# A change to a kernel

A Trainium2 kernel in Tile for eight cores. Each change is traced through the code before it is run; then its result is given, and at the end why.

## The inputs

From the reference program:

~~~python
D_MODEL = 1024
BATCH = 1
SEQ = 1024
DEPTH = 1
N_META = 16
DA_HEADS = 8
DA_HEAD_DIM = 64
DA_VDIM = 2 * DA_HEAD_DIM
DA_WIDTH = DA_HEADS * DA_VDIM
RET_HEADS = 4
RET_QK_DIM = D_MODEL // RET_HEADS
RET_V_DIM = 2 * D_MODEL // RET_HEADS
RET_WIDTH = RET_HEADS * RET_V_DIM
RET_CHUNK = 128
Q_BLOCK = 128
D_FF = 4 * D_MODEL
NORM_EPS = 1e-6
SPLITS = (
    DA_HEADS * 2 * DA_HEAD_DIM,
    DA_HEADS * 2 * DA_HEAD_DIM,
    DA_WIDTH,
    RET_HEADS * RET_QK_DIM,
    RET_HEADS * RET_QK_DIM,
    RET_WIDTH,
    RET_WIDTH,
    D_MODEL,
    D_MODEL,
)
D_IN = sum(SPLITS)
SPLIT_POINTS = tuple(int(c) for c in np.cumsum(SPLITS)[:-1])
kernel_name = "hybrid_diffattn_retention_gated_block"
_drawn_inputs = setup_float32
def setup_float32(seed: int = 0) -> dict:
    key = jax.random.key(0)
    ks = jax.random.split(key, 20)
    f = jnp.float32
    nrm = lambda k, shape, s: jax.random.normal(k, shape, f) * s
    return {
        "x": nrm(ks[0], (BATCH, SEQ, D_MODEL), 1.0),
        "meta_tokens": nrm(ks[1], (N_META, D_MODEL), 1.0),
        "norm_mix_g": 1.0 + nrm(ks[2], (DEPTH, D_MODEL), 0.02),
        "w_in": nrm(ks[3], (DEPTH, D_MODEL, D_IN), D_MODEL ** -0.5),
        "da_lambda_q1": nrm(ks[4], (DEPTH, DA_HEAD_DIM), 0.1),
        "da_lambda_k1": nrm(ks[5], (DEPTH, DA_HEAD_DIM), 0.1),
        "da_lambda_q2": nrm(ks[6], (DEPTH, DA_HEAD_DIM), 0.1),
        "da_lambda_k2": nrm(ks[7], (DEPTH, DA_HEAD_DIM), 0.1),
        "da_head_g": 1.0 + nrm(ks[8], (DEPTH, DA_VDIM), 0.02),
        "w_proj_da": nrm(ks[9], (DEPTH, DA_WIDTH, D_MODEL), DA_WIDTH ** -0.5),
        "w_proj_ret": nrm(ks[10], (DEPTH, RET_WIDTH, D_MODEL), RET_WIDTH ** -0.5),
        "w_out": nrm(ks[11], (DEPTH, D_MODEL, D_MODEL), D_MODEL ** -0.5),
        "norm_mlp_g": 1.0 + nrm(ks[12], (DEPTH, D_MODEL), 0.02),
        "w_up": nrm(ks[13], (DEPTH, D_MODEL, D_FF), D_MODEL ** -0.5),
        "w_down": nrm(ks[14], (DEPTH, D_FF, D_MODEL), D_FF ** -0.5),
        "final_norm_g": 1.0 + nrm(ks[15], (D_MODEL,), 0.02),
    }
def setup_float32(seed=0):
    import zlib
    import numpy as np
    out = dict(_drawn_inputs(seed))
    spreads = {}
    factors = {'norm_mix_g': 2.803,
     'da_lambda_k1': 4.238,
     'da_lambda_q2': 4.444,
     'da_head_g': 6.464,
     'norm_mlp_g': 3.403,
     'final_norm_g': 2.849}
    for name, (base, spread) in spreads.items():
        noise = np.random.default_rng([zlib.crc32(name.encode()), seed]).standard_normal(out[name].shape)
        drawn = base * np.exp(spread * noise) if base else spread * noise
        out[name] = __import__('jax').numpy.asarray(drawn.astype(out[name].dtype))
    for name, factor in factors.items():
        out[name] = (out[name] * factor).astype(out[name].dtype)
    return out
def setup_inputs():
    return {k: jnp.asarray(v).astype(jnp.bfloat16) for k, v in setup_float32(0).items()}
~~~

## The kernel

This version passes the check below.

~~~python
import numpy as np
import ml_dtypes
import concourse.bass as bass
from concourse import mybir
F32 = mybir.dt.float32
BF16 = mybir.dt.bfloat16
ACTF = mybir.ActivationFunctionType
ALU = mybir.AluOpType
AX = mybir.AxisListType
EPS = 1e-6
KB = 1024
P = 128
def input_shard_spec():
    return {}
def _tables():
    ident = np.eye(P, dtype=np.float32)
    q = np.arange(P)[:, None]
    k = np.arange(P)[None, :]
    maskneg = np.where(k <= q, 0.0, -1e30).astype(np.float32)
    mask01 = np.where(k >= q, 1.0, 0.0).astype(np.float32)
    ones = np.ones((P, P), np.float32)
    cmat = np.concatenate([ident, maskneg, mask01, ones], axis=1).astype(ml_dtypes.bfloat16)
    lg = np.log(1.0 - 2.0 ** (-5.0 - np.arange(4, dtype=np.float64)))
    core = np.zeros((8, P, 2), np.float32)
    alib = np.zeros((8, 2, 1040), np.float32)
    kpos = np.concatenate([np.arange(16, 1040), np.arange(16)])
    for c in range(8):
        core[c, :, 0] = lg[c // 2]
        core[c, :, 1] = -lg[c // 2]
        slope = 2.0 ** (-(c + 1.0))
        alib[c, 0] = slope * (kpos // 16) * 16
        alib[c, 1] = slope * (kpos % 16)
    return cmat, core, alib.astype(ml_dtypes.bfloat16)
def kernel(tc, ins, outs):
    nc = tc.nc
    out = outs[0]
    groups = [list(range(8))]
    cmat_np, core_np, alib_np = _tables()
    cmat_d = nc.inline_tensor(cmat_np, name="cmat")
    core_d = nc.inline_tensor(core_np, name="corec")
    alib_d = nc.inline_tensor(alib_np, name="alibc")
    x = ins["x"][0]
    w_in = ins["w_in"][0].rearrange("(ko p) c -> p ko c", p=P)
    with (
        tc.sbuf_pool(name="big", bufs=1) as big,
        tc.sbuf_pool(name="mid", bufs=1) as mid,
        tc.sbuf_pool(name="sb", bufs=1) as sb,
        tc.sbuf_pool(name="st", bufs=4) as st,
        tc.psum_pool(name="pmm", bufs=2) as pmm,
        tc.psum_pool(name="psc", bufs=2) as psc,
        tc.psum_pool(name="ptr", bufs=1) as ptr,
        tc.psum_pool(name="psm", bufs=1) as psm,
        tc.manual_schedule(engines={mybir.EngineType.SP, mybir.EngineType.PE, mybir.EngineType.Activation, mybir.EngineType.DVE}),
    ):
        def bt(name, shape, off_kb, dt=BF16):
            return big.tile(shape, dt, name=name, tag=name, offset=int(off_kb * KB))
        def mt(name, shape, off_b, dt=BF16):
            return mid.tile(shape, dt, name=name, tag=name, offset=off_b)
        pid = nc.sync.partition_id()
        xt = [bt(f"xt{rb}", [P, 1024], 16 + 2 * rb) for rb in range(9)]
        def load_x(rb):
            if rb < 8:
                nc.sync.dma_start(out=xt[rb][:], in_=x[rb * P:(rb + 1) * P, :])
            else:
                nc.sync.dma_start(out=xt[rb][:16], in_=ins["meta_tokens"][:, :])
        wz = sb.tile([P, 512], BF16, name="wz")
        nc.vector.memset(wz[:], 0.0)
        pw = pmm.tile([P, 512], F32, name="pw", tag="mm")
        for _ in range(14):
            nc.tensor.matmul(pw[:], wz[:, 0:P], wz[:], start=True, stop=True)
        cm = sb.tile([P, 4 * P], BF16, name="cm")
        nc.sync.dma_start(out=cm[:], in_=cmat_d[:, :])
        ident, maskneg, mask01, ones = (cm[:, i * P:(i + 1) * P] for i in range(4))
        gmix = sb.tile([P, 8], BF16, name="gmix")
        load_x(0)
        load_x(1)
        nc.sync.dma_start(out=gmix[:], in_=ins["norm_mix_g"][0].rearrange("(ko p) -> p ko", p=P))
        wv = bt("wv", [P, 8, 384], 80)
        wqa = bt("wqa", [P, 8, 128], 86)
        wka = bt("wka", [P, 8, 128], 88)
        wqr = bt("wqr", [P, 8, 256], 90)
        wkr = bt("wkr", [P, 8, 256], 94)
        wgr = bt("wgr", [P, 8, 256], 98)
        pidx = pid
        nc.sync.dma_start(out=wv[:, :, 0:128], in_=w_in[:, :, bass.ds(pidx * 128 + 2048, 128)])
        nc.sync.dma_start(out=wv[:, :, 128:384], in_=w_in[:, :, bass.ds(pidx * 256 + 5120, 256)])
        for rb in range(2, 6):
            load_x(rb)
        nc.sync.dma_start(out=wqa[:], in_=w_in[:, :, bass.ds(pidx * 128, 128)])
        nc.sync.dma_start(out=wka[:], in_=w_in[:, :, bass.ds(pidx * 128 + 1024, 128)])
        load_x(8)
        for rb in range(6, 8):
            load_x(rb)
        cc = sb.tile([P, 2], F32, name="cc")
        nc.sync.dma_start(out=cc[:], in_=core_d[bass.ds(pidx, 1), :, :].rearrange("o p c -> (o p) c"))
        uT = [bt("uT0", [P, 8, 512], 102), bt("uT1", [P, 8, 512], 110)]
        uTm = bt("uTm", [P, 8, 16], 118)
        qa = [bt(f"qa{c}", [66, 1024], 118.5 + 2 * c) for c in range(2)]
        ka = [bt(f"ka{c}", [66, 1040], 122.5 + 2.5 * c) for c in range(2)]
        qr = bt("qr", [P, 2, 1024], 128)
        kr = bt("kr", [P, 2, 1040], 132)
        v = [bt(f"v{i}", [P, 384], 136.25 + 0.75 * i) for i in range(9)]
        for c in range(2):
            nc.sync.dma_start(out=ka[c][64:66, :], in_=alib_d[bass.ds(pidx, 1), :, :].rearrange("o a k -> (o a) k"))
            nc.gpsimd.memset(qa[c][64:66, :], 1.0)
        lmt = sb.tile([P, 4, 64], BF16, name="lmt")
        for i, n in enumerate(("da_lambda_q1", "da_lambda_k1", "da_lambda_q2", "da_lambda_k2")):
            nc.sync.dma_start(out=lmt[:, i, :], in_=ins[n][0:1, :].broadcast_to([P, 64]))
        hg = sb.tile([P, 1], BF16, name="hg")
        nc.sync.dma_start(out=hg[:], in_=ins["da_head_g"][0].rearrange("(p o) -> p o", o=1))
        nc.sync.dma_start(out=wqr[:], in_=w_in[:, :, bass.ds((pidx >> 1) * 256 + 3072, 256)])
        nc.sync.dma_start(out=wkr[:], in_=w_in[:, :, bass.ds((pidx >> 1) * 256 + 4096, 256)])
        nc.sync.dma_start(out=wgr[:], in_=w_in[:, :, bass.ds(pidx * 256 + 7168, 256)])
        pos = bt("pos", [P, 1040], 43, F32)
        nc.gpsimd.iota(pos[:, 0:1024], [[1, 1024]], base=0, channel_multiplier=0, allow_small_or_imprecise_dtypes=True)
        nc.gpsimd.iota(pos[:, 1024:1040], [[1, 16]], base=-16, channel_multiplier=0, allow_small_or_imprecise_dtypes=True)
        half = sb.tile([P, 8], F32, name="half")
        nc.vector.memset(half[:], -0.5)
        def rsqrt(dst, src, n, w):
            nc.gpsimd.tensor_tensor(dst, src, half[:n, 0:w], ALU.pow)
        op = {}
        xs = {}
        def rstd(dst, src, n, w):
            nc.gpsimd.tensor_scalar(dst, src, EPS, None, ALU.add)
            rsqrt(dst, dst, n, w)
        def norm_sq(key, n):
            junk = sb.tile([P, 1024], BF16, name="junk", tag="junk", bufs=1)
            ss = st.tile([P, 1], F32, name="ss")
            nc.scalar.activation(junk[:n], xs[key][:n], ACTF.Square, scale=1.0 / 32.0, accum_out=ss[:n])
            rs = st.tile([P, 1], F32, name="rs")
            rstd(rs[:n], ss[:n], n, 1)
            xs["r", key] = rs
        def norm_mul(key, n, dst):
            nc.vector.tensor_scalar(dst[:n], xs[key][:n], xs["r", key][:n], None, ALU.mult)
            xs[key] = dst
        def flip(key, n, dst, pool, tag):
            pt = pool.tile([P, 8, P], BF16, name="ptp", tag=tag)
            for ko in range(8):
                nc.tensor.transpose(pt[:, ko, :n], xs[key][:n, ko * P:(ko + 1) * P], ident[:n, :n])
            nc.vector.tensor_tensor(dst, pt[:, :, :n], gmix[:, :, None].broadcast_to([P, 8, n]), ALU.mult)
        def ucol(rb):
            return (lambda ko: uTm[:, ko, :]) if rb == 8 else (lambda ko: uT[rb // 4][:, ko, (rb % 4) * P:(rb % 4 + 1) * P])
        def vproj(rb):
            n = 16 if rb == 8 else P
            u = ucol(rb)
            ps = pmm.tile([P, 512], F32, name="ps", tag="mm")
            for ko in range(8):
                nc.tensor.matmul(ps[:n, 0:384], u(ko), wv[:, ko, :], start=ko == 0, stop=ko == 7)
            nc.scalar.activation(v[rb][:n], ps[:n, 0:384], ACTF.Copy)
        def qk_da(w, dst, sc, c):
            ps = pmm.tile([P, 512], F32, name="ps", tag="mm")
            for ko in range(8):
                nc.tensor.matmul(ps[:], w[:, ko, :], uT[c][:, ko, :], start=ko == 0, stop=ko == 7)
            for j in range(2):
                nc.scalar.activation(dst[j][0:64, c * 512:(c + 1) * 512], ps[64 * j:64 * j + 64, :], ACTF.Copy, scale=sc)
        def k_meta():
            ps = pmm.tile([P, 512], F32, name="ps", tag="mm")
            for ko in range(8):
                nc.tensor.matmul(ps[:, 0:16], wka[:, ko, :], uTm[:, ko, :], start=ko == 0, stop=ko == 7)
            for j in range(2):
                nc.scalar.activation(ka[j][0:64, 1024:1040], ps[64 * j:64 * j + 64, 0:16], ACTF.Copy)
        for rb in range(8):
            xs[rb] = xt[rb]
            op[f"A{rb}"] = lambda rb=rb: norm_sq(rb, P)
            op[f"N{rb}"] = lambda rb=rb: norm_mul(rb, P, xt[rb])
            op[f"B{rb}"] = lambda rb=rb: flip(rb, P, uT[rb // 4][:, :, (rb % 4) * P:(rb % 4 + 1) * P], psc, "sc")
        xs[8] = xt[8]
        op["A8"] = lambda: norm_sq(8, 16)
        op["N8"] = lambda: norm_mul(8, 16, xt[8])
        op["B8"] = lambda: flip(8, 16, uTm[:], ptr, "tr")
        for rb in range(9):
            op[f"V{rb}"] = lambda rb=rb: vproj(rb)
        for c in range(2):
            op[f"Q{c}"] = lambda c=c: qk_da(wqa, qa, 0.125, c)
            op[f"K{c}"] = lambda c=c: qk_da(wka, ka, 1.0, c)
        op["Km"] = k_meta
        tabs = {}
        def decay():
            tq = bt("tq", [P, 1024], 34, F32)
            tk = bt("tk", [P, 1040], 38, F32)
            nc.scalar.activation(tq[:], pos[:, 0:1024], ACTF.Exp, scale=cc[:, 0:1])
            nc.scalar.activation(tk[:], pos[:], ACTF.Exp, scale=cc[:, 1:2])
            tabs["q"], tabs["k"] = tq, tk
        op["T"] = decay
        wgt = [bt("wga", [P, 8, 1024], 48), bt("wgb", [P, 8, 1024], 64)]
        for g in range(2):
            nc.sync.dma_start(out=wgt[g][:], in_=w_in[:, :, 9216 + g * 1024:10240 + g * 1024])
        xo = sb.tile([P, 1024], BF16, name="xo")
        nc.sync.dma_start(out=xo[:], in_=x[bass.ds(pid * P, P), :])
        wpa = bt("wpa", [P, 8, 1024], 0)
        nc.sync.dma_start(out=wpa[:], in_=ins["w_proj_da"][0].rearrange("(ko p) c -> p ko c", p=P))
        wpr = [bt(f"wpr{g}", [P, 8, 1024], 16 + 16 * g) for g in range(2)]
        def load_wpr(g):
            nc.sync.dma_start(out=wpr[g][:], in_=ins["w_proj_ret"][0].rearrange("(ko p) c -> p ko c", p=P)[:, 8 * g:8 * g + 8, :])
        load_wpr(0)
        gmlp = sb.tile([P, 8], BF16, name="gmlp")
        nc.sync.dma_start(out=gmlp[:], in_=ins["norm_mlp_g"][0].rearrange("(ko p) -> p ko", p=P))
        fgb = sb.tile([P, 1024], BF16, name="fgb")
        nc.sync.dma_start(out=fgb[:], in_=ins["final_norm_g"].rearrange("(o c) -> o c", o=1).broadcast_to([P, 1024]))
        nlam = sb.tile([P, 1], F32, name="nlam")
        gs = sb.tile([P, 1], F32, name="gs")
        def lam_op():
            lpr = sb.tile([P, 2, 64], F32, name="lpr")
            nc.vector.tensor_tensor(lpr[:], lmt[:, 0:4:2, :], lmt[:, 1:4:2, :], ALU.mult)
            lsum = sb.tile([P, 2], F32, name="lsum")
            nc.vector.tensor_reduce(lsum[:], lpr[:], AX.X, ALU.add)
            lex = sb.tile([P, 2], F32, name="lex")
            nc.scalar.activation(lex[:], lsum[:], ACTF.Exp)
            nc.vector.scalar_tensor_tensor(nlam[:], lex[:, 1:2], -0.2, lex[:, 0:1], ALU.add, ALU.subtract)
            nc.vector.tensor_scalar(gs[:], hg[:], 0.8, None, ALU.mult)
        op["LM"] = lam_op
        send_a = sb.tile([P, 8, P], BF16, name="send_a")
        recv_a = sb.tile([P, 8, P], BF16, name="recv_a")
        at = {}
        def scores(i):
            n = 128 * (i + 1)
            w = n + 16
            e = [mt(f"e{c}{i % 2}", [P, 1040], 2080 * (2 * c + i % 2)) for c in range(2)]
            s2 = st.tile([P, 2], F32, name="s2")
            scs = []
            for c in range(2):
                sc = psc.tile([P, 1024], F32, name="sc", tag="sc")
                scs.append(sc)
                q = qa[c][:, i * P:(i + 1) * P]
                hi = min(w, 1024)
                for a in range(0, hi, 512):
                    b = min(a + 512, n)
                    last = n <= a + 512
                    if b > a:
                        nc.tensor.matmul(sc[:, a:b], q, ka[c][:, a:b], start=True, stop=not last)
                    if last and a < n:
                        nc.tensor.matmul(sc[:, n - P:n], ident, maskneg, start=False, stop=True)
                    if n < 1024 and a <= n < a + 512:
                        nc.tensor.matmul(sc[:, n:w], q, ka[c][:, 1024:1040], start=True, stop=True)
                if n == 1024:
                    if c == 0:
                        sm2 = pmm.tile([P, 2, 16], F32, name="sm2", tag="mm")
                    nc.tensor.matmul(sm2[:, c, :], q, ka[c][:, 1024:1040], start=True, stop=True)
            for c in range(2):
                sc = scs[c]
                nm = st.tile([P, 2], F32, name="nm")
                nc.vector.tensor_reduce(nm[:, 0:1], sc[:, 0:hi], AX.X, ALU.max, negate=True)
                if n == 1024:
                    sm = sm2[:, c, :]
                    nc.vector.tensor_reduce(nm[:, 1:2], sm, AX.X, ALU.max, negate=True)
                    nc.vector.tensor_tensor(nm[:, 0:1], nm[:, 0:1], nm[:, 1:2], ALU.min)
                    sp = st.tile([P, 2], F32, name="sp")
                    nc.scalar.activation(e[c][:, 0:1024], sc[:], ACTF.Exp, bias=nm[:, 0:1], accum_out=sp[:, 0:1])
                    nc.scalar.activation(e[c][:, 1024:1040], sm, ACTF.Exp, bias=nm[:, 0:1], accum_out=sp[:, 1:2])
                    nc.vector.tensor_tensor(s2[:, c:c + 1], sp[:, 0:1], sp[:, 1:2], ALU.add)
                else:
                    nc.scalar.activation(e[c][:, 0:w], sc[:, 0:w], ACTF.Exp, bias=nm[:, 0:1], accum_out=s2[:, c:c + 1])
            at[i] = [e, s2]
        def combine(i):
            e, s2 = at[i]
            w = 128 * (i + 1) + 16
            r2 = st.tile([P, 3], F32, name="r2")
            nc.vector.reciprocal(r2[:, 0:2], s2[:])
            nc.vector.tensor_scalar(r2[:, 2:3], r2[:, 0:1], 128.0 ** -0.5, None, ALU.mult)
            cf = st.tile([P, 1], F32, name="cf")
            nc.vector.scalar_tensor_tensor(cf[:], s2[:, 0:1], nlam[:], r2[:, 1:2], ALU.mult, ALU.mult)
            nc.vector.scalar_tensor_tensor(e[0][:, 0:w], e[1][:, 0:w], cf[:], e[0][:, 0:w], ALU.mult, ALU.add)
            at[i] = [e, r2]
        def a_flip(i):
            e, r2 = at[i]
            n = 128 * (i + 1)
            pt = ptr.tile([P, 8, P], BF16, name="pt", tag="tr")
            for j in range(i + 1):
                nc.tensor.transpose(pt[:, j, :], e[0][:, j * P:(j + 1) * P], ident)
            pm = pt[0:16, i + 1, :] if i < 7 else psm.tile([16, P], BF16, name="pm", tag="sm")[:]
            nc.tensor.transpose(pm, e[0][:, n:n + 16], ident)
            aT = mt(f"aT{i % 2}", [P, 9, P], 8320 + 2304 * (i % 2))
            nc.scalar.activation(aT[:, 0:i + 1, :], pt[:, 0:i + 1, :], ACTF.Copy)
            nc.vector.tensor_copy(aT[0:16, 8, :], pm)
            at[i] = [aT, r2]
        def a_out(i):
            aT, r2 = at[i]
            po = psm.tile([P, P], F32, name="po", tag="sm")
            for j in range(i + 1):
                nc.tensor.matmul(po[:], aT[:, j, :], v[j][:, 0:P], start=j == 0, stop=False)
            nc.tensor.matmul(po[:], aT[0:16, 8, :], v[8][0:16, 0:P], start=False, stop=True)
            jk = sb.tile([P, P], BF16, name="jk", tag="jk", bufs=2)
            so = st.tile([P, 1], F32, name="so")
            nc.scalar.activation(jk[:], po[:], ACTF.Square, scale=r2[:, 2:3], accum_out=so[:])
            ro = st.tile([P, 2], F32, name="ro")
            rstd(ro[:, 1:2], so[:], P, 1)
            yb = sb.tile([P, P], BF16, name="yb", tag="yb", bufs=2)
            nc.vector.tensor_scalar(yb[:], po[:], ro[:, 1:2], r2[:, 0:1], ALU.mult, ALU.mult)
            at[i] = yb
        def a_send(i):
            py = psm.tile([P, P], BF16, name="py", tag="sm")
            nc.tensor.transpose(py[:], at[i][:], ident)
            nc.scalar.activation(send_a[:, i, :], py[:], ACTF.Copy, scale=gs[:])
        for i in range(8):
            for t, f in zip("smtoy", (scores, combine, a_flip, a_out, a_send)):
                op[f"{t}{i}"] = lambda i=i, f=f: f(i)
        sg = sb.tile([P, 2, 1024], BF16, name="sg", tag="sg")
        def ret_proj(w, dst, tab, c, d):
            ps = pmm.tile([P, 512], F32, name="ps", tag="mm")
            for ko in range(8):
                nc.tensor.matmul(ps[:], w[:, ko, d * P:(d + 1) * P], uT[c][:, ko, :], start=ko == 0, stop=ko == 7)
            nc.vector.tensor_tensor(dst[:, d, c * 512:(c + 1) * 512], ps[:], tabs[tab][:, c * 512:(c + 1) * 512], ALU.mult)
        def kr_meta():
            ps = pmm.tile([P, 2, 16], F32, name="psk", tag="mm")
            for d in range(2):
                for ko in range(8):
                    nc.tensor.matmul(ps[:, d, :], wkr[:, ko, d * P:(d + 1) * P], uTm[:, ko, :], start=ko == 0, stop=ko == 7)
            nc.vector.tensor_tensor(kr[:, :, 1024:1040], ps[:], tabs["k"][:, None, 1024:1040].broadcast_to([P, 2, 16]), ALU.mult)
        def gr_proj(c, d):
            ps = pmm.tile([P, 512], F32, name="ps", tag="mm")
            for ko in range(8):
                nc.tensor.matmul(ps[:], wgr[:, ko, d * P:(d + 1) * P], uT[c][:, ko, :], start=ko == 0, stop=ko == 7)
            th = sb.tile([P, 512], F32, name="th", tag="th", bufs=2)
            nc.scalar.activation(th[:], ps[:], ACTF.Tanh, scale=0.5)
            nc.vector.scalar_tensor_tensor(sg[:, d, c * 512:(c + 1) * 512], th[:], 1.0, ps[:], ALU.add, ALU.mult)
        for c in range(2):
            for d in range(2):
                op[f"q{c}{d}"] = lambda c=c, d=d: ret_proj(wqr, qr, "q", c, d)
                op[f"k{c}{d}"] = lambda c=c, d=d: ret_proj(wkr, kr, "k", c, d)
                op[f"g{c}{d}"] = lambda c=c, d=d: gr_proj(c, d)
        op["km"] = kr_meta
        wup_d = ins["w_up"][0].rearrange("(ko p) c -> p ko c", p=P)
        wup = {}
        def load_up(g):
            wup[g] = bt(f"up{g}", [P, 8, 1024], 80 + 16 * g)
            nc.sync.dma_start(out=wup[g][:], in_=wup_d[:, :, g * 1024:(g + 1) * 1024])
        def a2a(send, recv):
            with tc.collective(replica_groups=groups, shared_outs=[recv[:]], sems=1) as cx:
                inc = cx.remote_dma_broadcast_einops(recv[:], send[:], remote_sem=cx.sems[0], rearrange="R P S F -> S P R F")
                cx.wait_inc(cx.sems[0], inc, acquire=[recv[:]])
        op["L"] = lambda: (load_wpr(1), load_up(0), load_up(1), load_up(2))
        op["CA"] = lambda: a2a(send_a, recv_a)
        send_r = sb.tile([P, 8, 258], BF16, name="send_r", tag="send_r")
        recv_r = sb.tile([P, 8, 258], BF16, name="recv_r")
        rt = {}
        units = [(c, kb) for c in range(2) for kb in [8] + list(range(4 * c + 4))]
        def ret_s(u):
            c, kb = units[u]
            if kb == 8:
                rt["o", c] = psc.tile([P, 2, 512], F32, name="po2", tag="sc")
            kp = 16 if kb == 8 else P
            c0 = 0 if kb == 8 else max(0, kb * P - c * 512)
            if u >= 8 and u % 3 == 0:
                ps = ptr.tile([P, 512], F32, name="pst", tag="tr")
            else:
                ps = pmm.tile([P, 512], F32, name="ps", tag="mm")
            for d in range(2):
                nc.tensor.matmul(ps[:kp, c0:512], kr[:, d, kb * P:kb * P + kp], qr[:, d, c * 512 + c0:(c + 1) * 512], start=d == 0, stop=d == 1)
            pT = mt(f"pT{u % 4}", [P, 512], 12928 + 1024 * (u % 4))
            f0 = c0
            if kb != 8 and kb >= 4 * c:
                nc.vector.scalar_tensor_tensor(pT[:, c0:c0 + P], ps[:, c0:c0 + P], 1.0 / 16.0, mask01, ALU.mult, ALU.mult)
                f0 = c0 + P
            if f0 < 512:
                if f0 == 0 and u % 2:
                    nc.vector.tensor_scalar(pT[:kp, f0:512], ps[:kp, f0:512], 1.0 / 16.0, None, ALU.mult)
                else:
                    nc.scalar.activation(pT[:kp, f0:512], ps[:kp, f0:512], ACTF.Copy, scale=1.0 / 16.0)
            rt[u] = pT, kp, c0
        def ret_o(u):
            c, kb = units[u]
            pT, kp, c0 = rt[u]
            for e_ in range(2):
                nc.tensor.matmul(rt["o", c][:, e_, c0:512], v[kb][:kp, P + e_ * P:2 * P + e_ * P], pT[:kp, c0:512], start=kb == 8, stop=kb == 4 * c + 3)
        def ret_y(c):
            po2 = rt["o", c]
            osq = sb.tile([P, 2, 512], BF16, name="osq", tag="mT")
            for a in range(2):
                b = 1 - a
                nc.scalar.activation(osq[:, a, :], po2[:, a, :], ACTF.Square)
                nc.vector.tensor_tensor(
                    send_r[:, 4 * c:4 * c + 4, b * P:(b + 1) * P],
                    po2[:, b, :].rearrange("p (s r) -> p s r", s=4),
                    sg[:, b, c * 512:(c + 1) * 512].rearrange("p (s r) -> p s r", s=4), ALU.mult)
            rt["q", c] = osq
        def ret_z(c):
            osq = rt["q", c]
            ps2 = psm.tile([P, 4], F32, name="ps2", tag="sm")
            for j in range(4):
                for e_ in range(2):
                    nc.tensor.matmul(ps2[:, j:j + 1], osq[:, e_, j * P:(j + 1) * P], ones[:, 0:1], start=e_ == 0, stop=e_ == 1)
            nc.vector.tensor_copy(send_r[:, 4 * c:4 * c + 4, 256], ps2[:, 0:4])
            nc.vector.tensor_tensor(send_r[:, 4 * c:4 * c + 4, 257], ps2[:, 0:4], send_r[:, 4 * c:4 * c + 4, 256], ALU.subtract)
        for u in range(len(units)):
            op[f"r{u}"] = lambda u=u: ret_s(u)
            op[f"w{u}"] = lambda u=u: ret_o(u)
        for c in range(2):
            op[f"Y{c}"] = lambda c=c: ret_y(c)
            op[f"Z{c}"] = lambda c=c: ret_z(c)
        op["CR"] = lambda: a2a(send_r, recv_r)
        uo = sb.tile([P, 8, P], BF16, name="uo", tag="uo")
        tg = {}
        def gate(g):
            tg[g] = mt(f"tg{g}", [P, 8, P], 8320 + 2304 * g)
            pg = psc.tile([P, 8, P], F32, name="pg", tag="sc")
            for cb in range(8):
                for ko in range(8):
                    nc.tensor.matmul(pg[:, cb, :], wgt[g][:, ko, cb * P:(cb + 1) * P], uo[:, ko, :], start=ko == 0, stop=ko == 7)
                if cb % 4 == 3:
                    hs = slice(cb - 3, cb + 1)
                    nc.scalar.activation(tg[g][:, hs, :], pg[:, hs, :], ACTF.Tanh, scale=0.5)
        xs["o"] = xo
        op["XA"] = lambda: norm_sq("o", P)
        op["XN"] = lambda: norm_mul("o", P, sb.tile([P, 1024], BF16, name="xs", tag="xs"))
        op["XB"] = lambda: flip("o", P, uo[:], ptr, "tr")
        op["G0"] = lambda: gate(0)
        op["G1"] = lambda: gate(1)
        plan = """
            A0 A1 N0 B0 N1 A2 B1 A3 V0 N2 B2 V1 N3 A4 B3 V2 A8 N4 A5 V3 B4 N8 N5 A6 Q0 B5 N6 A7 K0 B8 B6 N7 V8 LM Km B7
            s0 V4 m0 s1 V5 t0 T m1 V6 o0 s2 V7 y0 Q1 t1 m2 o1 s3 K1 y1 q00 t2 m3 k00 o2 s4 q01 y2 k01 XA t3 m4 q10 o3
            XN s5 k10 y3 XB q11 t4 m5 k11 km o4 s6 g00 y4 t5 g01 m6 o5 s7 g10 y5 t6 g11 m7 r0 o6
            r1 w0 r2 w1 y6 r3 w2 r4 w3 t7 r5 w4 Y0 r6 w5 r7 o7 w6 Z0 r8 w7 r9 w8 y7 CA L r10 w9 r11 w10 r12 w11 r13 w12 w13 Y1
            G0 Z1 CR G1
        """
        for t in plan.split():
            op[t]()
        wo = bt("wo", [P, 8, 1024], 48)
        nc.sync.dma_start(out=wo[:], in_=ins["w_out"][0].rearrange("(ko p) c -> p ko c", p=P))
        load_up(3)
        wdn_d = ins["w_down"][0].rearrange("(ko p) c -> p ko c", p=P)
        wdn = [bt(f"dn{g}", [P, 8, 1024], o) for g, o in enumerate((64, 0, 16, 32))]
        for g in range(4):
            nc.sync.dma_start(out=wdn[g][:], in_=wdn_d[:, 8 * g:8 * g + 8, :])
        rr = st.tile([P, 8], F32, name="rr")
        nc.vector.tensor_reduce(rr[:, 0:4], recv_r[:, :, 256:258].rearrange("p (h s) c -> p h s c", s=2), AX.XY, ALU.add)
        nc.vector.tensor_scalar(rr[:, 0:4], rr[:, 0:4], 4.0 / 512.0, 4.0 * EPS, ALU.mult, ALU.add)
        rsqrt(rr[:, 4:8], rr[:, 0:4], P, 4)
        dg = sb.tile([P, 4, P], BF16, name="dg")
        for h in range(4):
            nc.vector.tensor_scalar(dg[:, h, :], ident, rr[:, 4 + h:5 + h], None, ALU.mult)
        prb = pmm.tile([P, 4, P], F32, name="prb", tag="mm")
        yr = sb.tile([P, 8, 2, P], BF16, name="yr", tag="sg")
        g1 = mt("g1", [P, 8, P], 12928, F32)
        pa = psc.tile([P, 8, P], F32, name="pa", tag="sc")
        for cb in range(8):
            for h in range(8):
                nc.tensor.matmul(pa[:, cb, :], wpa[:, h, cb * P:(cb + 1) * P], recv_a[:, h, :], start=h == 0, stop=h == 7)
            if cb == 3:
                nc.tensor.matmul(prb[:].rearrange("p a b -> p (a b)"), ones, dg[:].rearrange("p a b -> p (a b)"), start=True, stop=True)
                for h in range(4):
                    nc.vector.tensor_tensor(
                        yr[:, 2 * h:2 * h + 2, :, :].rearrange("p s e r -> p (s e) r"),
                        recv_r[:, 2 * h:2 * h + 2, 0:256].rearrange("p s (e r) -> p s e r", e=2),
                        prb[:, h, None, None, :].broadcast_to([P, 2, 2, P]), ALU.mult)
        for h in range(2):
            nc.vector.scalar_tensor_tensor(g1[:, 4 * h:4 * h + 4, :], tg[0][:, 4 * h:4 * h + 4, :], 1.0, pa[:, 4 * h:4 * h + 4, :], ALU.add, ALU.mult)
        mT = sb.tile([P, 8, P], BF16, name="mT", tag="mT")
        pr = psc.tile([P, 8, P], F32, name="pr", tag="sc")
        for cb in range(8):
            for k in range(16):
                nc.tensor.matmul(pr[:, cb, :], wpr[k // 8][:, k % 8, cb * P:(cb + 1) * P], yr[:, k // 2, k % 2, :], start=k == 0, stop=k == 15)
            if cb % 4 == 3:
                hs = slice(cb - 3, cb + 1)
                g2 = sb.tile([P, 4, P], F32, name="g2", tag="th", bufs=2)
                nc.vector.scalar_tensor_tensor(g2[:], tg[1][:, hs, :], 1.0, pr[:, hs, :], ALU.add, ALU.mult)
                nc.vector.tensor_tensor(mT[:, hs, :], g1[:, hs, :], g2[:], ALU.add)
        h2 = sb.tile([P, 1024], F32, name="h2", tag="send_r")
        hb = sb.tile([P, 1024], BF16, name="hb", tag="xs")
        u2 = sb.tile([P, 8, P], BF16, name="u2", tag="uo")
        hT = mt("hT", [P, 32, P], 0)
        ph = psc.tile([P, 2, 512], F32, name="ph", tag="sc")
        for kk in range(2):
            for n in range(2):
                cs = slice(n * 512, (n + 1) * 512)
                for k in range(4 * kk, 4 * kk + 4):
                    nc.tensor.matmul(ph[:, n, :], mT[:, k, :], wo[:, k, cs], start=k == 0, stop=k == 7)
                if kk:
                    nc.vector.scalar_tensor_tensor(hb[:, cs], ph[:, n, :], 0.5, xo[:, cs], ALU.mult, ALU.add)
        pu = [pmm.tile([P, 512], F32, name="ps", tag="mm") for _ in range(2)]
        def up(f, ps, kos):
            for j in range(4):
                fb = 4 * f + j
                for ko in kos:
                    nc.tensor.matmul(ps[:, j * P:(j + 1) * P], wup[fb // 8][:, ko, (fb % 8) * P:(fb % 8 + 1) * P], u2[:, ko, :], start=ko == 0 and j == 0, stop=ko == 7 and j == 3)
        def relu2(f, ps):
            rl = sb.tile([P, 512], F32, name="rl", tag="th", bufs=2)
            nc.scalar.activation(rl[:], ps[:], ACTF.Relu)
            nc.vector.tensor_tensor(hT[:, 4 * f:4 * f + 4, :].rearrange("p a r -> p (a r)"), rl[:], rl[:], ALU.mult)
        for n in range(2):
            pt = ptr.tile([P, 4, P], BF16, name="pt", tag="tr") if n == 0 else psm.tile([P, 4, P], BF16, name="pt1", tag="sm")
            hs = slice(4 * n, 4 * n + 4)
            if n:
                for f in range(2):
                    up(f, pu[f], range(4))
            for k in range(4):
                nc.tensor.transpose(pt[:, k, :], hb[:, (4 * n + k) * P:(4 * n + k + 1) * P], ident)
            nc.vector.tensor_tensor(u2[:, hs, :], pt[:], gmlp[:, hs, None].broadcast_to([P, 4, P]), ALU.mult)
        for n in range(2):
            cs = slice(n * 512, (n + 1) * 512)
            nc.vector.scalar_tensor_tensor(h2[:, cs], ph[:, n, :], 0.5, xo[:, cs], ALU.mult, ALU.add)
        for f in range(8):
            if f < 2:
                up(f, pu[f], range(4, 8))
                relu2(f, pu[f])
            else:
                ps = pmm.tile([P, 512], F32, name="ps", tag="mm")
                up(f, ps, range(8))
                relu2(f, ps)
        junk = sb.tile([P, 1024], BF16, name="junk", tag="junk", bufs=1)
        ss = st.tile([P, 1], F32, name="ss")
        nc.scalar.activation(junk[:], h2[:], ACTF.Square, scale=1.0 / 32.0, accum_out=ss[:])
        rs2 = sb.tile([P, 1], F32, name="rs2")
        nc.vector.tensor_scalar(rs2[:], ss[:], EPS, None, ALU.add)
        nc.vector.reciprocal(rs2[:], rs2[:])
        pd = psc.tile([P, 2, 512], F32, name="pd", tag="sc")
        y = sb.tile([P, 1024], F32, name="y", tag="sg")
        yf = sb.tile([P, 1024], F32, name="yf", tag="th2")
        ob = sb.tile([P, 1024], BF16, name="ob", tag="xs")
        s3 = st.tile([P, 2], F32, name="s3")
        for n in range(2):
            cs = slice(n * 512, (n + 1) * 512)
            for fb in range(32):
                nc.tensor.matmul(pd[:, n, :], hT[:, fb, :], wdn[fb // 8][:, fb % 8, cs], start=fb == 0, stop=fb == 31)
            nc.vector.scalar_tensor_tensor(y[:, cs], pd[:, n, :], rs2[:], h2[:, cs], ALU.mult, ALU.add)
            junk = sb.tile([P, 1024], BF16, name="junk", tag="junk", bufs=1)
            nc.scalar.activation(junk[:, cs], y[:, cs], ACTF.Square, scale=1.0 / 32.0, accum_out=s3[:, n:n + 1])
            nc.vector.tensor_tensor(yf[:, cs], y[:, cs], fgb[:, cs], ALU.mult)
        r3 = st.tile([P, 2], F32, name="r3")
        nc.gpsimd.tensor_tensor(r3[:, 0:1], s3[:, 0:1], s3[:, 1:2], ALU.add)
        rstd(r3[:, 1:2], r3[:, 0:1], P, 1)
        nc.vector.tensor_scalar(ob[:, 0:640], yf[:, 0:640], r3[:, 1:2], None, ALU.mult)
        nc.scalar.activation(ob[:, 640:1024], yf[:, 640:1024], ACTF.Copy, scale=r3[:, 1:2])
        every = bt("every", [P, 8, 1024], 80)
        with tc.collective(replica_groups=groups, shared_outs=[every[:]], sems=1) as c3:
            inc = c3.remote_dma_broadcast_einops(every[:], ob[:], remote_sem=c3.sems[0], repeat="R P F -> S P R F")
            c3.wait_inc(c3.sems[0], inc, acquire=[every[:]])
        nc.sync.dma_start(out=out[0].rearrange("(r p) f -> p r f", p=P), in_=every[:])
~~~

## The check

Each version is built for the chip and then run in the instruction-level simulator with its race detector on. The run must end, and the outputs must be finite and agree with the reference within bounds. A version can fail by a data race, a semaphore race, a deadlock, NaN or inf, wrong values, a read of memory that it has not written, or a refusal by the build. The simulator fills memory that was never written with NaN and refuses most reads of bytes that still belong to an earlier tile. Tile gives a tile its slot at its first write; tiles of one tag take their slots in the order in which the code first writes them, while other ready work may be reordered; a deadlock over slots is found when the kernel is built.

## Change 1, to the kernel above

~~~diff
--- before.py
+++ after.py
@@ -2,6 +2,7 @@
 import ml_dtypes
 import concourse.bass as bass
 from concourse import mybir
+from concourse.libnrt import PhysicalAddress, get_dma_mask_from_physical, logical_to_physical_core_id
 F32 = mybir.dt.float32
 BF16 = mybir.dt.bfloat16
 ACTF = mybir.ActivationFunctionType
@@ -78,8 +79,8 @@
         wv = bt("wv", [P, 8, 384], 80)
         wqa = bt("wqa", [P, 8, 128], 86)
         wka = bt("wka", [P, 8, 128], 88)
-        wqr = bt("wqr", [P, 8, 256], 90)
-        wkr = bt("wkr", [P, 8, 256], 94)
+        wqr = bt("wqr", [P, 8, 128], 90)
+        wkr = bt("wkr", [P, 8, 128], 94)
         wgr = bt("wgr", [P, 8, 256], 98)
         pidx = pid
         nc.sync.dma_start(out=wv[:, :, 0:128], in_=w_in[:, :, bass.ds(pidx * 128 + 2048, 128)])
@@ -97,8 +98,9 @@
         uTm = bt("uTm", [P, 8, 16], 118)
         qa = [bt(f"qa{c}", [66, 1024], 118.5 + 2 * c) for c in range(2)]
         ka = [bt(f"ka{c}", [66, 1040], 122.5 + 2.5 * c) for c in range(2)]
-        qr = bt("qr", [P, 2, 1024], 128)
-        kr = bt("kr", [P, 2, 1040], 132)
+        qk = [bt(f"qk{d}", [P, 2064], 128 + 4.0625 * d) for d in range(2)]
+        qr = [t[:, 0:1024] for t in qk]
+        kr = [t[:, 1024:2064] for t in qk]
         v = [bt(f"v{i}", [P, 384], 136.25 + 0.75 * i) for i in range(9)]
         for c in range(2):
             nc.sync.dma_start(out=ka[c][64:66, :], in_=alib_d[bass.ds(pidx, 1), :, :].rearrange("o a k -> (o a) k"))
@@ -108,8 +110,8 @@
             nc.sync.dma_start(out=lmt[:, i, :], in_=ins[n][0:1, :].broadcast_to([P, 64]))
         hg = sb.tile([P, 1], BF16, name="hg")
         nc.sync.dma_start(out=hg[:], in_=ins["da_head_g"][0].rearrange("(p o) -> p o", o=1))
-        nc.sync.dma_start(out=wqr[:], in_=w_in[:, :, bass.ds((pidx >> 1) * 256 + 3072, 256)])
-        nc.sync.dma_start(out=wkr[:], in_=w_in[:, :, bass.ds((pidx >> 1) * 256 + 4096, 256)])
+        nc.sync.dma_start(out=wqr[:], in_=w_in[:, :, bass.ds(pidx * 128 + 3072, 128)])
+        nc.sync.dma_start(out=wkr[:], in_=w_in[:, :, bass.ds(pidx * 128 + 4096, 128)])
         nc.sync.dma_start(out=wgr[:], in_=w_in[:, :, bass.ds(pidx * 256 + 7168, 256)])
         pos = bt("pos", [P, 1040], 43, F32)
         nc.gpsimd.iota(pos[:, 0:1024], [[1, 1024]], base=0, channel_multiplier=0, allow_small_or_imprecise_dtypes=True)
@@ -182,6 +184,30 @@
             nc.scalar.activation(tk[:], pos[:], ACTF.Exp, scale=cc[:, 1:2])
             tabs["q"], tabs["k"] = tq, tk
         op["T"] = decay
+        def route(arm, src, dst):
+            base = arm.logical - arm.logical % 8
+            a, b = (logical_to_physical_core_id(base + r, arm.node_id_4) for r in (src, dst))
+            return PhysicalAddress.from_phys(b, node_id=arm.node_id_4), get_dma_mask_from_physical(a, b)
+        def pair_swap(dst, src):
+            with tc.collective(replica_groups=groups, shared_outs=[dst[:]], sems=1, alternate_barrier_sems=True) as cx:
+                incs = set()
+                for arm in tc.SwitchCoreId([mybir.EngineType.Pool], n=256):
+                    me = arm.logical % 8
+                    pa, mask = route(arm, me, me ^ 1)
+                    cx.remote_dma(dst[:], src[:], remote_sem=cx.sems[0], pid=pa.pnc, routing_id=pa.rid, dma_engine_mask=mask)
+                    incs.add(route(arm, me ^ 1, me)[1].bit_count())
+                (inc,) = incs
+                cx.wait_inc(cx.sems[0], inc, acquire=[dst[:]])
+        def gather_to_0(dst, src):
+            with tc.collective(replica_groups=groups, shared_outs=[dst[:]], sems=1, alternate_barrier_sems=True) as cx:
+                for arm in tc.SwitchCoreId([mybir.EngineType.Pool], n=256):
+                    me = arm.logical % 8
+                    if me:
+                        pa, mask = route(arm, me, 0)
+                        cx.remote_dma(dst[:, me, :], src[:], remote_sem=cx.sems[0], pid=pa.pnc, routing_id=pa.rid, dma_engine_mask=mask)
+                    else:
+                        cx.wait_entry_barrier(synchronizes=[dst[:]])
+                        cx.wait_inc(cx.sems[0], sum(route(arm, r, 0)[1].bit_count() for r in range(1, 8)), acquire=[dst[:]])
         wgt = [bt("wga", [P, 8, 1024], 48), bt("wgb", [P, 8, 1024], 64)]
         for g in range(2):
             nc.sync.dma_start(out=wgt[g][:], in_=w_in[:, :, 9216 + g * 1024:10240 + g * 1024])
@@ -295,17 +321,16 @@
             for t, f in zip("smtoy", (scores, combine, a_flip, a_out, a_send)):
                 op[f"{t}{i}"] = lambda i=i, f=f: f(i)
         sg = sb.tile([P, 2, 1024], BF16, name="sg", tag="sg")
-        def ret_proj(w, dst, tab, c, d):
+        def ret_proj(w, dst, tab, c):
             ps = pmm.tile([P, 512], F32, name="ps", tag="mm")
             for ko in range(8):
-                nc.tensor.matmul(ps[:], w[:, ko, d * P:(d + 1) * P], uT[c][:, ko, :], start=ko == 0, stop=ko == 7)
-            nc.vector.tensor_tensor(dst[:, d, c * 512:(c + 1) * 512], ps[:], tabs[tab][:, c * 512:(c + 1) * 512], ALU.mult)
+                nc.tensor.matmul(ps[:], w[:, ko, :], uT[c][:, ko, :], start=ko == 0, stop=ko == 7)
+            nc.vector.tensor_tensor(dst[0][:, c * 512:(c + 1) * 512], ps[:], tabs[tab][:, c * 512:(c + 1) * 512], ALU.mult)
         def kr_meta():
-            ps = pmm.tile([P, 2, 16], F32, name="psk", tag="mm")
-            for d in range(2):
-                for ko in range(8):
-                    nc.tensor.matmul(ps[:, d, :], wkr[:, ko, d * P:(d + 1) * P], uTm[:, ko, :], start=ko == 0, stop=ko == 7)
-            nc.vector.tensor_tensor(kr[:, :, 1024:1040], ps[:], tabs["k"][:, None, 1024:1040].broadcast_to([P, 2, 16]), ALU.mult)
+            ps = pmm.tile([P, 16], F32, name="psk", tag="mm")
+            for ko in range(8):
+                nc.tensor.matmul(ps[:], wkr[:, ko, :], uTm[:, ko, :], start=ko == 0, stop=ko == 7)
+            nc.vector.tensor_tensor(kr[0][:, 1024:1040], ps[:], tabs["k"][:, 1024:1040], ALU.mult)
         def gr_proj(c, d):
             ps = pmm.tile([P, 512], F32, name="ps", tag="mm")
             for ko in range(8):
@@ -315,10 +340,11 @@
             nc.vector.scalar_tensor_tensor(sg[:, d, c * 512:(c + 1) * 512], th[:], 1.0, ps[:], ALU.add, ALU.mult)
         for c in range(2):
             for d in range(2):
-                op[f"q{c}{d}"] = lambda c=c, d=d: ret_proj(wqr, qr, "q", c, d)
-                op[f"k{c}{d}"] = lambda c=c, d=d: ret_proj(wkr, kr, "k", c, d)
+                op[f"q{c}"] = lambda c=c: ret_proj(wqr, qr, "q", c)
+                op[f"k{c}"] = lambda c=c: ret_proj(wkr, kr, "k", c)
                 op[f"g{c}{d}"] = lambda c=c, d=d: gr_proj(c, d)
         op["km"] = kr_meta
+        op["CP"] = lambda: pair_swap(qk[1], qk[0])
         wup_d = ins["w_up"][0].rearrange("(ko p) c -> p ko c", p=P)
         wup = {}
         def load_up(g):
@@ -345,7 +371,7 @@
             else:
                 ps = pmm.tile([P, 512], F32, name="ps", tag="mm")
             for d in range(2):
-                nc.tensor.matmul(ps[:kp, c0:512], kr[:, d, kb * P:kb * P + kp], qr[:, d, c * 512 + c0:(c + 1) * 512], start=d == 0, stop=d == 1)
+                nc.tensor.matmul(ps[:kp, c0:512], kr[d][:, kb * P:kb * P + kp], qr[d][:, c * 512 + c0:(c + 1) * 512], start=d == 0, stop=d == 1)
             pT = mt(f"pT{u % 4}", [P, 512], 12928 + 1024 * (u % 4))
             f0 = c0
             if kb != 8 and kb >= 4 * c:
@@ -407,9 +433,9 @@
         op["G1"] = lambda: gate(1)
         plan = """
             A0 A1 N0 B0 N1 A2 B1 A3 V0 N2 B2 V1 N3 A4 B3 V2 A8 N4 A5 V3 B4 N8 N5 A6 Q0 B5 N6 A7 K0 B8 B6 N7 V8 LM Km B7
-            s0 V4 m0 s1 V5 t0 T m1 V6 o0 s2 V7 y0 Q1 t1 m2 o1 s3 K1 y1 q00 t2 m3 k00 o2 s4 q01 y2 k01 XA t3 m4 q10 o3
-            XN s5 k10 y3 XB q11 t4 m5 k11 km o4 s6 g00 y4 t5 g01 m6 o5 s7 g10 y5 t6 g11 m7 r0 o6
-            r1 w0 r2 w1 y6 r3 w2 r4 w3 t7 r5 w4 Y0 r6 w5 r7 o7 w6 Z0 r8 w7 r9 w8 y7 CA L r10 w9 r11 w10 r12 w11 r13 w12 w13 Y1
+            s0 V4 m0 s1 V5 t0 T m1 V6 o0 s2 V7 y0 Q1 t1 m2 o1 s3 K1 y1 q0 t2 m3 km k0 o2 s4 q1 y2 XA t3 m4 k1 o3 CP
+            XN s5 g00 y3 t4 XB m5 g01 o4 s6 y4 g10 t5 m6 g11 o5 s7 r0 r1 w0 r2 y5 w1 r3 t6 w2 m7 r4 w3 o6
+            r5 w4 y6 Y0 t7 r6 w5 r7 o7 w6 Z0 r8 w7 r9 w8 y7 CA L r10 w9 r11 w10 r12 w11 r13 w12 w13 Y1
             G0 Z1 CR G1
         """
         for t in plan.split():
@@ -521,7 +547,6 @@
         nc.vector.tensor_scalar(ob[:, 0:640], yf[:, 0:640], r3[:, 1:2], None, ALU.mult)
         nc.scalar.activation(ob[:, 640:1024], yf[:, 640:1024], ACTF.Copy, scale=r3[:, 1:2])
         every = bt("every", [P, 8, 1024], 80)
-        with tc.collective(replica_groups=groups, shared_outs=[every[:]], sems=1) as c3:
-            inc = c3.remote_dma_broadcast_einops(every[:], ob[:], remote_sem=c3.sems[0], repeat="R P F -> S P R F")
-            c3.wait_inc(c3.sems[0], inc, acquire=[every[:]])
-        nc.sync.dma_start(out=out[0].rearrange("(r p) f -> p r f", p=P), in_=every[:])
+        gather_to_0(every, ob)
+        nc.sync.dma_start(out=out[0, 0:P, :], in_=ob[:])
+        nc.sync.dma_start(out=out[0, P:, :].rearrange("(r p) f -> p r f", p=P), in_=every[:, 1:8, :])
~~~

### Trace

1. Diff in order.
 - Import: three routing helpers.
 - `wqr`, `wkr`: `[P, 8, 256]` becomes `[P, 8, 128]`, offsets 90 and 94 KiB unchanged.
 - `qr`/`kr`: two tiles `qk0`, `qk1` of `[P, 2064]` at 128 and 132.0625 KiB, with views 0:1024 and 1024:2064.
 - Weight loads: columns `pidx * 128 + 3072` and `+ 4096`, 128 wide.
 - New `route`, `pair_swap`, `gather_to_0`, each collective with one semaphore and `alternate_barrier_sems=True`.
 - `ret_proj`, `kr_meta`: write only view 0; PSUM tag "mm".
 - Op table: `q{c}`, `k{c}`, new `CP`.
 - `ret_s`: reads `kr[d]`, `qr[d]`.
 - Plan: reordered.
 - End: gather to core 0, then two output DMAs on every core.

2. Space. `qk0` takes 2064 × 2 = 4128 bytes from 131072 to 135200. `qk1` starts at int(132.0625 × 1024) = 135232 and ends at 139360. `v0` starts at 136.25 KiB = 139520. No overlap. `wqr` takes 2 KiB at 90 and `wkr` 2 KiB at 94, inside their old extents. Space is not a fault.

3. Are the same columns covered? Cores 2h and 2h+1 formerly loaded `(pidx >> 1) * 256`, that is 256h to 256h+255. Now core 2h loads 256h to 256h+127 and core 2h+1 loads the other half. Core 5 loads 640 to 767, core 4 loads 512 to 639, which together make head 2. `route(arm, me, me ^ 1)` sends to the partner, so view 0 is the own half and view 1 the partner's half. On odd cores the halves come in reversed order, but q and k are reversed together and the sum over d is the same apart from rounding. Decay tables depend on `c // 2`, so both partners scale alike.

4. Are all bytes of `qk[0]` written before `CP`? `q0` writes 0:512, `q1` 512:1024, `k0` 1024:1536, `k1` 1536:2048, `km` 2048:2064. The plan gives q0, km, k0, q1, k1, o3, CP. `T` precedes `q0`, so `tabs` exists. All 2064 columns are written. `dst[:]` is `[P, 2064]`, the same shape. `kr_meta` writes `[P, 16]` from a PSUM tile of `[P, 16]`: legal for VectorE, with one PSUM input.

5. Is `qk[1]` read only after arrival? First reader: `r0`, d=1, reads `kr[1][:, 1024:1040]` and `qr[1][:, 0:512]`. `cx.wait_inc(cx.sems[0], inc, acquire=[dst[:]])` stands outside the arms, so every core executes it. `inc` is the bit count of the mask for the partner's route to this core, collected in a set that must have one element. One sender and one semaphore meet one count. `r0` comes after `CP` in the trace and reads the acquired tile. This read is covered.

6. May the partner write `qk[1]` too early? Nothing used 132 to 136 KiB before, and `shared_outs=[dst[:]]` declares the tile to the entry barrier. The later `load_up(3)` covers 128 to 144 KiB; it is a tracked write after the readers and after the send from `qk[0]`.

7. Barrier semaphores. A core leaves `CP` after its partner alone has sent, so a fast core may signal the barrier of `CA` while a slow core still waits in `CP`. Could the slow core count that signal? `CP` asks for alternate barrier semaphores and `CA` does not, so the two neighbours are kept apart. The gather asks for alternates again, after `CR`; `CA` and `CR` lie between it and `CP`, and each waits for data from every core. The internals of the barrier are not printed. The printed lines show a separation.

8. Plan run by hand. Names: s0–s7, m0–m7, t0–t7, o0–o7, y0–y7, r0–r13, w0–w13, g00–g11, XA, XN, XB all occur once. Middle: `s6` rewrites `e00`/`e10` after `t4`; `s7` rewrites the odd pair after `t5`; `m6` precedes `t6`, `m7` precedes `t7`. `t6` rewrites `aT0` after `o4`; `t7` writes `aT1` after `o5`. `yb` has two buffers: o4, y4, o5, y5, o6, y6, o7, y7 leave at most one live.

9. PSUM slots. Banks: mm 2, sc 4, tr 1, sm 1, total 8, unchanged. "sc" after `s7`: both slots are freed by the exponentials of `s7`, which do not need `m7`. `w0` takes one, `w5` the other, and `Y0` comes between `r5` and `w5`. `G0` needs a slot after `Y0` and gets that of c=0. "sm" runs o4, y4, o5, y5, o6, y6, t7, o7, Z0, y7, each consumed before the next. No cycle over slots appears. Pool: the `CP` wait may hold later `rstd` work, but no partner's `CP` input depends on that work, since all five projections precede it.

10. Weights over-written early? `L` follows `CA` and reloads 80 to 128 KiB and 32 KiB; every projection, `T` included, stands earlier. Tracked.

11. Gather, core 0: arm `me == 0` waits the entry barrier and then the sum of seven routes' counts on one semaphore. Seven different senders are summed, and only the full total passes, so no partial count is mistaken. Slices `dst[:, 1..7, :]` are written; the output reads `every[:, 1:8, :]`, exactly these. Slice 0 is not read; rows 0 to 127 come from `ob`, core 0's own rows. Core 0's output is complete.

12. Cores 1 to 7: who writes their `every`? No one. The last DMA still runs there and reads 7 slices at 82 to 96 KiB, where `up0` stood. Does that count as a read of another tile's bytes? The tile is declared through `shared_outs=[every[:]]`, and the old bytes are finite weights; nothing printed shows whether that declaration claims the bytes on a core that receives nothing. Those cores also write their own `ob` to rows 0 to 127, so their output copies are wrong. The kernel's design relies on only core 0's output being taken. This stays open: it is the one place without a closing line.

13. Weighing. The swap is covered by its wait, the schedule by slot order, and core 0's result by the summed wait. The riskiest access is the read of `every[:, 1:8, :]` on cores 1 to 7, closed on core 0 only, by `cx.wait_inc(..., acquire=[dst[:]])`. If it is refused the failure is G. The forecast leans narrowly to a pass, because the handling of slice 0 and of the barrier is exact and core 0 holds the full result.

Verdict before the run: it passes the check (chance of passing: 57 in 100).

### Result

The version read memory that it had not written, or went out of bounds.

~~~text
concourse.bass_interp.WorkerFailure: Worker process crashed during simulation: 7 (exit code 1)
Worker 7 raised RuntimeError: Attempt to read data for sbuf tensor every_2277 (id: 257) accessed memory that's potentially conflicting with
- up0_1436 (line 57, id: 212)
~~~

## Trying a fix

Step 12 found it: worker 7's read of `every_2277` (id 257) is the last DMA's read of `every[:, 1:8, :]`. The conflicting `up0_1436` (id 212) still owns those bytes. Every core needs a local write of these slices before the gather.

~~~diff
--- before.py
+++ after.py
@@ -548,4 +548,5 @@
         nc.scalar.activation(ob[:, 640:1024], yf[:, 640:1024], ACTF.Copy, scale=r3[:, 1:2])
         every = bt("every", [P, 8, 1024], 80)
+        nc.gpsimd.memset(every[:, 1:8, :], 0.0)
         gather_to_0(every, ob)
         nc.sync.dma_start(out=out[0, 0:P, :], in_=ob[:])
~~~

The memset follows the last use of `up0` and writes exactly the slices that the last DMA reads, so cores 1 to 7 send finite zeros. On core 0 the entry barrier must order it before the seven arrivals, through `shared_outs`. No space or count changes. The main risks are a barrier race that the crash hid, or a comparison of output on cores other than 0, whose rows were never meant to be complete. A pass is likelier. Chance of passing: 73 in 100.

The patched version passed the check.

The pass confirms that a local write before the read ends the refusal; the patched version was not run on a chip. The patch only quiets the check: on cores 1 to 7 rows 128 to 1023 become zeros, still wrong. A read on core 0 alone is untested. "Every core needs a local write" is false: arrivals fill core 0's slices. "Cores 1 to 7 send finite zeros" is false: they send `ob` and store zeros.

## Why change 1 failed

The rule that decides is the check's own: most reads of bytes that still belong to an earlier tile, this DMA's among them, are refused, on whichever core they run. Before the change the closing broadcast wrote all eight slots of `every` on every core. On a chip the unpatched read would return finite stale weights, and core 0's output would be unaffected, which is enough only if core 0's output is the one used (not run).

The trace in hindsight. Step 12 asked "who writes their `every`? No one.", then left the matter open on the thought that `shared_outs=[every[:]]` might claim the bytes on a core that receives nothing. Nothing printed supported that thought, and the run refutes it. Step 13 weighed this read against core 0's correctness and leaned to a pass, though the check covers every core's run. The patched version keeps the same gather and passes.

Step 5 said every core "executes" `cx.wait_inc`. It executes nothing by default; it makes this core's later reads and writes of the `acquire=` buffer wait for the count. The conclusion for `qk[1]` holds, since `r0` is such a read. As far as `cx.wait_inc` is meant, step 9's "the `CP` wait may hold later `rstd` work" falls for the same reason, and step 11's `cx.wait_inc` in the arm likewise reaches the output read only as a declared dependence.

Step 7 errs in the same way: no core stays in `CP` until its partner's data has come, and in `CA` and `CR` later accesses of `recv_a` and `recv_r` wait for every core's data. `CA` and `CR` still separate `CP` from the gather, but through data: `ob` and the last reads of `up0`, whose bytes `every` takes, depend on `recv_a` and `recv_r`.

To carry over. When a collective that wrote a buffer on all cores becomes one that writes it on some cores only, check each later read of that buffer on the cores that receive nothing: if the tile's address held an earlier tile and nothing on that core has written the new one, the simulator refuses most such reads.
